# A change to a kernel

A Trainium2 kernel in raw Bass. Each change is traced through the code before it is run; then its result is given, and at the end why.

## The inputs

From the reference program:

~~~python
D_MODEL = 1024
BATCH = 1
SEQ = 256
DEPTH = 2
MLA_HEADS = 8
MLA_Q_LORA = 256
MLA_KV_LORA = 128
MLA_NOPE = 64
MLA_ROPE = 32
MLA_V = 64
MLA_WIDTH = MLA_HEADS * MLA_V
DIFF_HEADS = 4
DIFF_HEAD_DIM = 64
DIFF_WIDTH = DIFF_HEADS * 2 * DIFF_HEAD_DIM
DIFF_ROT = DIFF_HEAD_DIM // 4
ROPE_THETA = 500000.0
Q_BLOCK = 128
DEEPNORM_ALPHA = (2 * DEPTH) ** 0.25
DEEPNORM_BETA = (8 * DEPTH) ** -0.25
LN_EPS = 1e-5
RMS_EPS = 1e-6
IN_SPLITS = (MLA_Q_LORA, MLA_KV_LORA, MLA_ROPE, MLA_WIDTH,
             DIFF_WIDTH, DIFF_WIDTH, DIFF_WIDTH, DIFF_WIDTH, 2 * D_MODEL)
IN_COLS = sum(IN_SPLITS)
GRID_W = 64
CTX_LEN = 256
N_MIXERS = 2
N_HEADS = 16
N_KV_HEADS = 4
HEAD_DIM = 64
GROUP = N_HEADS // N_KV_HEADS
Q_WIDTH = N_HEADS * HEAD_DIM
KV_WIDTH = N_KV_HEADS * HEAD_DIM
WINDOW = 128
BLOCK = 128
SPAN = BLOCK + 2 * WINDOW
ROPE_BASE = 10000.0
AXIS_DIM = HEAD_DIM // 2
FOURIER_GROUPS = 4
FOURIER_GROUP_CH = D_MODEL // FOURIER_GROUPS
D_FF = 2816
N_MOD = 9
NEG_INF = -1e30
def setup_inputs(seed=0):
    out = dict(first_inputs(seed))
    for name, value in second_inputs(seed + 1).items():
        if name != "x":
            out[name + "_2"] = value
    return out
def setup_inputs(seed=0):
    import zlib
    import numpy as np
    out = dict(_drawn_inputs(seed))
    spreads = {}
    factors = {'g_q': 8.0,
     'w_q_up': 3.138,
     'g_kv': 8.0,
     'w_kv_up': 2.707,
     'diff_lambda': 3.002,
     'g_diff': 8.0,
     'w_branch_a': 2.687,
     'b_merge': 8.0,
     'mod_b_2': 4.091,
     'attn_bqkv_2': 8.0,
     'attn_sink_2': 8.0}
    for name, (base, spread) in spreads.items():
        noise = np.random.default_rng([zlib.crc32(name.encode()), seed]).standard_normal(out[name].shape)
        drawn = base * np.exp(spread * noise) if base else spread * noise
        out[name] = __import__('jax').numpy.asarray(drawn.astype(out[name].dtype))
    for name, factor in factors.items():
        out[name] = (out[name] * factor).astype(out[name].dtype)
    return out
~~~

## The kernel

This version passes the check below. Parts that the changes do not touch are left out, as marked.

~~~python
import math
from contextlib import ExitStack, contextmanager
import numpy as np
import concourse.bass as bass
from concourse import mybir
F32 = mybir.dt.float32
F32R = mybir.dt.float32r
ACT = mybir.ActivationFunctionType
ALU = mybir.AluOpType
AX = mybir.AxisListType
P = 128
TOK = 256
NT = TOK // P
D = 1024
KD = D // P
LAYERS = 2
Q_LORA, KV_LORA, ROPE = 256, 128, 32
HEADS, NOPE, DV = 8, 64, 64
QK = NOPE + ROPE
DHEADS, DD = 4, 64
DROT = DD // 4
LOW = Q_LORA + KV_LORA + ROPE
WIDE = 4608
GATE_A, Q_D, K_D, V_D, GATE_B, GATES = 0, 512, 1024, 1536, 2048, 2560
# ... lines 25 to 39 left out
MOD_COLS = N_MOD * KD
MOD_CHUNKS = N_MOD * D // 512
CTX_CHUNKS = 5 * D // 512 // LAYERS
FGROUPS, FCH = 4, 256
RAW_SLOTS = 4
PIECE = 1024
LOAD = 2 * PIECE
# ... lines 47 to 52 stand in the diff
SCORE = ["score0", "score1"]
BANKS = ACC + TURN + SCORE
DIFF_BANKS = [SCORE, ACC[2:]]
C_LAT, C_CTX, G_Q, G_KV, G_DIFF, N_SMALL = 0, KD, 2 * KD, 2 * KD + 4, 2 * KD + 6, 2 * KD + 8
class Counts:
    def __init__(self):
        self.value, self.steps = {}, {}
    def next(self, name, n=1):
        self.value[name] = self.value.get(name, 0) + n
        self.steps[name] = self.steps.get(name, 0) + n
        return self.value[name]
# ... lines 64 to 66 left out
    def loop(self, eng, times, per):
        before, steps = dict(self.value), dict(self.steps)
        with eng.Fori(0, times) as turn:
            for name, n in per.items():
                self.value[name] = before.get(name, 0) + turn * n
            yield turn
            made = {k: v - steps.get(k, 0) for k, v in self.steps.items() if v != steps.get(k, 0)}
            assert made == {k: v for k, v in per.items() if v}, f"the loop's body makes {made}, not {per}"
# ... lines 75 to 81 stand in the diff
            return scope[0].enter_context(nc.sbuf_tensor(name, shape, dt))
        def sem(name):
            return ctx.enter_context(nc.semaphore(name))
        bank = {b: ctx.enter_context(nc.psum_tensor(b, [P, 512], F32)) for b in BANKS}
        raw = sb("raw", [P, RAW_SLOTS, LOAD])
        w_hi = sb("w_hi", [P, SPLIT_SLOTS, PIECE], F32R)
        w_lo = sb("w_lo", [P, SPLIT_SLOTS, PIECE], F32R)
        x = sb("x", [P, NT, D])
        xT_hi = sb("xT_hi", [P, KD, TOK], F32R)
        xT_lo = sb("xT_lo", [P, KD, TOK], F32R)
# ... lines 92 to 101 left out
        mod_ctx = sb("mod_ctx", [P, MOD_COLS])
# ... lines 103 to 126 left out
        wide = sb("wide", [P, NT, WIDE])
        work = sb("work", [P, 3072])
        v_a = sb("v_a", [P, NT, HEADS * DV])
        qkT = sb("qkT", [P, 2 * HEADS, TOK])
# ... lines 131 to 134 left out
        low_sq = sb("low_sq", [P, 4])
# ... lines 136 to 140 left out
        diff_sq = sb("diff_sq", [P, DHEADS * NT])
# ... lines 142 to 144 left out
        k_a = work[:, 1536:3072].rearrange("p (t h n) -> p t h n", t=NT, h=HEADS)
        probs = work[:, 0:2048].rearrange("p (s n) -> p s n", s=4)
        probsT = work[:, 2048:3072].rearrange("p (s k q) -> p s k q", s=2, k=NT)
        lam_rows = work[:, 0:LAYERS * 4 * DD]
        lam_prod = work[:, 512:512 + LAYERS * 2 * DD].rearrange("p (a d) -> p a d", d=DD)
# ... lines 150 to 156 stand in the diff
        gate_row = sb("gate_row", [P, D])
        turned_more = sb("turned_more", [P, 2, 512])
        gate_diag = sb("gate_diag", [P, KD, P])
        gated = sb("gated", [P, NT, D])
# ... lines 161 to 193 left out
        moved = {b: sem(b + "_moved") for b in BANKS}
        raw_in = [sem(f"raw_in{s}") for s in range(RAW_SLOTS)]
        hi_ready = sem("hi_ready")
        lo_ready = sem("lo_ready")
        piece_done = sem("piece_done")
# ... lines 199 to 204 left out
        bias_in = sem("bias_in")
# ... lines 206 to 213 left out
        low_std = sem("low_std")
# ... lines 215 to 221 left out
        gates_ready = sem("gates_ready")
# ... lines 223 to 226 left out
        diff_std = sem("diff_std")
# ... lines 228 to 247 left out
        def _(sp):
            c = Counts()
            slot_at = [0]
            sp.dma_start(x[:], a["x"][0].rearrange("(t p) d -> p t d", p=P)).then_inc(x_in, 16)
            sp.dma_start(ident[:], a["ident"]).then_inc(x_in, 16)
            sp.dma_start(lam_rows, a["diff_lambda"].rearrange("l a d -> (l a d)").partition_broadcast(P)).then_inc(small_in, 16)
            sp.dma_start(sink[:], a["attn_sink_2"][0].partition_broadcast(P)).then_inc(small_in, 16)
# ... lines 255 to 260 left out
            ):
                sp.dma_start(small_rows[at:at + n, :], src).then_inc(small_in, 16)
            sp.dma_start(modb_rows, a["mod_b_2"].rearrange("l (v p) -> v l p", p=P)).then_inc(small_in, 16)
            def slot():
                slot_at[0] += 1
                sp.wait_ge(lo_ready, 2 * c.next("load"))
                return (slot_at[0] - 1) % RAW_SLOTS
            def load(view, src):
                s = slot()
                dst = view(raw[:, s, :])
                half = dst.shape[1] // 2
                for rows in (slice(0, half), slice(half, 2 * half)):
                    sp.dma_start(dst[:, rows, :], src[:, rows, :]).then_inc(raw_in[s], 16)
            def halves(src, n=512):
                for k in (0, 4):
                    load(lambda r: r.rearrange("p (k n) -> p k n", k=4)[:, :, 0:n], src[:, k:k + 4, :])
            w_in = a["w_in"].rearrange("l (k p) n -> l p k n", p=P)
# ... lines 278 to 281 left out
            w_out = a["w_out"].rearrange("l (k p) n -> l p k n", p=P)
            two = lambda n: lambda r: r.rearrange("p (h n) -> p h n", h=2)[:, :, 0:n]
            four = lambda r: r.rearrange("p (k n) -> p k n", k=4)
# ... lines 285 to 297 stand in the diff
                for n in range(2):
                    halves(w_out[l, :, :, n * 512:n * 512 + 512])
# ... lines 300 to 302 left out
            def ffn(l, j):
                def up(at):
                    for k in (0, 4):
                        s = slot()
                        dst = raw[:, s, :].rearrange("p (k h n) -> p k h n", k=4, h=2)
                        for h in range(2):
                            sp.dma_start(dst[:, :, h, :], w_up[l, j, :, k:k + 4, h, at]).then_inc(raw_in[s], 16)
# ... lines 310 to 333 left out
            sp.wait_ge(x_ready, 2 + 2 * LAYERS + 2 * 6)
            sp.dma_start(out[0].rearrange("(t p) d -> p t d", p=P), x[:]).then_inc(out_done, 16)
            sp.wait_ge(out_done, 16)
        @block.gpsimd
        def _(pool):
# ... lines 339 to 342 left out
            def mod_load(l, at):
                for i in range(4):
                    s = i % MOD_RING
                    pool.wait_ge(mod_step, 2 * c.next("mod load"))
                    pool.dma_start(mod_raw[:, s, :, :], w_mod[l, :, 2 * i:2 * i + 2, at]).then_inc(mod_in[s], 16)
            def mods_of(l, j):
                with c.loop(pool, 6, {"mod load": 4}) as i:
                    mod_load(l, bass.ds(i * 512 + j * (6 * 512), 512))
            def norm_rows(gamma, beta):
                pool.dma_start(ln_rows[:, 0, :], gamma.partition_broadcast(P)).then_inc(ln_in, 16)
# ... lines 353 to 364 stand in the diff
            norm_rows(a["ln_g_2"][0, 0], a["ln_b_2"][0, 0])
            mods_of(0, 2)
            mods_of(1, 0)
            pool.wait_ge(ctx_ready, 2)
            pool.dma_start(qkv_bias[:], a["attn_bqkv_2"][0].partition_broadcast(P)).then_inc(att_in, 16)
# ... lines 370 to 385 left out
        def _(pe):
            c = Counts()
            piece_at, turn_at = [0], [0]
            def piece():
                pe.wait_ge(lo_ready, c.next("piece") + RAW_PIECES)
                piece_at[0] += 1
                return (piece_at[0] - 1) % SPLIT_SLOTS
            def take(b):
                pe.wait_ge(moved[b], c.next(b))
                return bank[b]
# ... lines 396 to 403 left out
            def product(dst, xh, xl, wh, wl, start, stop):
                nc.tensor.matmul(dst, xh, wh, start=start, stop=False)
                nc.tensor.matmul(dst, xh, wl, start=False, stop=False)
                return nc.tensor.matmul(dst, xl, wh, start=False, stop=stop)
# ... lines 408 to 419 left out
            def project(banks, pieces, k0=0, n=512, after=None, xh=xT_hi, xl=xT_lo):
                dst = [take(b) for b in banks]
                for i in range(pieces):
# ... lines 423 to 432 left out
                    m.then_inc(piece_done, 1)
            def mod_sum(ctx_too):
                pe.wait_ge(mod_step, c.next("mod", 8) + 2 * MOD_RING)
                dst = take("score1")
                for i, acc in enumerate((acc_lat, acc_ctx) if ctx_too else (acc_lat,)):
                    for j in range(4):
                        m = nc.tensor.matmul(dst[:, 4 * i + j:4 * i + j + 1], acc[:, 1, j * P:j * P + P], ones[:, 0:1],
                                             start=True, stop=True)
                m.then_inc(full["score1"], 1)
# ... lines 442 to 444 left out
            dst = take(b)
            for l in range(LAYERS):
                m = nc.tensor.transpose(dst[:, l * MOD_COLS:(l + 1) * MOD_COLS], modb_rows[:, l, :],
                                        ident[0:MOD_COLS, 0:MOD_COLS])
            m.then_inc(full[b], 1)
# ... lines 450 to 467 stand in the diff
                    dst = take(b)
                    for i, f in enumerate(tiles):
# ... lines 470 to 475 left out
                for k in range(2):
                    for half in range(2):
# ... lines 478 to 481 left out
                        m.then_inc(piece_done, 1)
                dst = [take(b) for b in ACC]
                for n in range(4):
# ... lines 485 to 489 left out
                    m.then_inc(piece_done, 1)
# ... lines 491 to 525 left out
                def values(h, turned_in, v, width):
                    landed(turned_in)
                    b = ACC[h % 2]
                    dst = take(b)
                    for t in range(NT):
                        for kt in range(NT):
                            m = nc.tensor.matmul(dst[:, t * width:(t + 1) * width], probsT[:, h % 2, kt, t * P:t * P + P],
                                                 v(kt), start=kt == 0, stop=kt == NT - 1)
# ... lines 534 to 544 stand in the diff
                        head_values(h - 1)
                def diff_scores(h):
                    for m_ in range(2):
                        b = DIFF_BANKS[h % 2][m_]
                        dst = take(b)
# ... lines 550 to 557 left out
                diff_values = lambda h: values(h, turned_in[h], lambda kt: wide[:, kt, V_D + h * P:V_D + h * P + P], P)
                for h in range(DHEADS):
                    pe.wait_ge(diff_probs, c.next("probs"))
                    turned_in[h] = turn_probs(probs[:, h % 2 * 2, :])
                    if h + 2 < DHEADS:
                        diff_scores(h + 2)
# ... lines 564 to 569 stand in the diff
                             else wide[:, t, GATE_B + (k - 4) * P:GATE_B + (k - 4) * P + P])
                for n in range(2):
                    project(ACC[0:2], 2, k0=0, after=after)
# ... lines 573 to 578 left out
            def gate_rows():
                pe.wait_ge(diag_ready, c.next("diag"))
                for n in range(2):
                    b = SCORE[n]
                    nc.tensor.matmul(take(b)[:], ones[:], gate_diag[:, 4 * n:4 * n + 4, :], start=True, stop=True).then_inc(full[b], 1)
            def ffn(after, mods, then=None):
# ... lines 585 to 596 left out
                per = {"piece": 8, "acc0": 1, "acc1": 1, "acc2": 1, "acc3": 1, "turn0": 1, "turn1": 1,
# ... lines 598 to 614 left out
                for k in range(KF - 2):
# ... lines 616 to 621 left out
                    down(k, s, 1).then_inc(piece_done, 1)
                pe.wait_ge(moved[last], last_at)
                slots = [piece(), piece()]
                for n in range(2):
                    for k, s in zip((KF - 2, KF - 1), slots):
                        m = down(k, s, n)
                        if n:
                            m.then_inc(piece_done, 1)
# ... lines 630 to 729 left out
        def _(act):
            c = Counts()
            split_at, turn_at = [0], [0]
            def split(n=1):
                for _ in range(n):
                    i = split_at[0]
                    split_at[0] += 1
                    s = i // 2 % RAW_SLOTS
# ... lines 738 to 744 stand in the diff
                return bank[b]
            def products(n):
                act.wait_ge(piece_done, c.next("piece", n) + SPLIT_SLOTS)
            def step(i):
                i.then_inc(act_step, 1)
                act.wait_ge(act_step, c.next("step"))
# ... lines 751 to 760 left out
            def turn_by_feature(g, scales, place):
                src = filled(turn_bank(g))
                for i, (scale, shift) in enumerate(scales):
                    at = slice(i * TOK, i * TOK + TOK)
# ... lines 765 to 774 left out
            nc.scalar.activation(silu_c[:], cols[:, 0:2 * KD], ACT.Silu).then_inc(moved[b], 1)
# ... lines 776 to 780 left out
            def norm_root(x=x):
                for t in range(NT):
                    act.wait_ge(mean_ready, c.next("mean"))
                    step(nc.scalar.activation(squares[:, t, :], x[:, t, :], ACT.Square, bias=neg_mean[:, t:t + 1],
                                              accum_out=square_sum[:, t:t + 1]))
# ... lines 786 to 792 stand in the diff
                c.next("score1", 4)
                def chunk(banks, dst):
                    split(4)
                    products(4)
                    for t in range(NT):
                        d = dst(t)
                        nc.scalar.activation(d, bank[banks[t]][:, 0:d.shape[-1]], ACT.Copy).then_inc(moved[banks[t]], 1)
# ... lines 800 to 802 left out
                act.wait_ge(moved["acc3"], c.next("acc3 moved") + 1)
                for t in range(NT):
                    nc.scalar.activation(work[:, t * 512:t * 512 + Q_LORA], low[:, t, 0:Q_LORA], ACT.Square,
                                         accum_out=low_sq[:, t:t + 1])
                    m = nc.scalar.activation(work[:, t * 512 + Q_LORA:t * 512 + 384], low[:, t, Q_LORA:Q_LORA + KV_LORA], ACT.Square,
                                             accum_out=low_sq[:, 2 + t:3 + t])
                m.then_inc(low_sq_ready, 1)
# ... lines 810 to 817 stand in the diff
                products(4)
                for half in range(2):
                    for t in range(NT):
                        b = ACC[2 * half + t]
                        nc.scalar.activation(q_a[:, t, half * 384:half * 384 + 384], bank[b][:, 0:384], ACT.Copy).then_inc(moved[b], 1)
                split(4)
                products(4)
                for half in range(2):
                    for t in range(NT):
                        b = ACC[2 * half + t]
                        kv = bank[b][:].rearrange("p (h n) -> p h n", n=NOPE + DV)
                        nc.scalar.activation(k_a[:, t, 4 * half:4 * half + 4, 0:NOPE], kv[:, :, 0:NOPE], ACT.Copy).then_inc(kv_moved, 1)
# ... lines 830 to 837 stand in the diff
                for u in range(12):
                    b = next_turn()
                    if u % 2 == 0:
                        dst, width = (qkT[0:QK, 2 * u:2 * u + 2, :], QK) if u < 8 else (qkdT[:, 2 * (u - 8):2 * (u - 8) + 2, :], P)
# ... lines 842 to 844 left out
                def exps(b, p, h, m_, scale):
                    c.next(b)
                    for t in range(NT):
                        m = nc.scalar.activation(p[:, t * TOK:t * TOK + TOK], bank[b][:, t * TOK:t * TOK + TOK], ACT.Exp,
                                                 bias=neg_max[:, h, 2 * m_ + t:2 * m_ + t + 1], scale=scale,
                                                 accum_out=row_sum[:, h, 2 * m_ + t:2 * m_ + t + 1])
                    m.then_inc(moved[b], 1)
                for h in range(HEADS):
                    c.next(ACC[h % 2])
# ... lines 854 to 862 stand in the diff
                        exps(DIFF_BANKS[h % 2][m_], probs[:, h % 2 * 2 + m_, :], h, m_, DIFF_SCALE)
                def diff_squares(h):
                    src = filled(ACC[h % 2])
                    for t in range(NT):
                        m = nc.scalar.activation(turned[:, h % 2, t * P:t * P + P], src[:, t * P:t * P + P], ACT.Square,
                                                 accum_out=diff_sq[:, NT * h + t:NT * h + t + 1])
                    m.then_inc(diff_sq_ready, 1)
                diff_exps(0)
                diff_exps(1)
                for h in range(DHEADS):
# ... lines 873 to 878 stand in the diff
                nc.scalar.preload_act_table(ACT.Sqrt)
                inverse_root(diff_var, "diff_var", diff_inv[:], diff_std)
                turn_plain(xT_hi, range(2))
# ... lines 882 to 893 left out
            def turn_modulated(mod, j):
                act.wait_ge(moved["score1"], c.now("score1") + 1)
                scale, shift = (3 * j + 1) * KD, 3 * j * KD
# ... lines 897 to 899 left out
            def ffn(src, mods, then=None, last=False):
                nc.scalar.preload_act_table(ACT.Silu)
                def chunk(half):
                    split(4)
                    products(4)
                    for t in range(NT):
                        nc.scalar.activation(silu_g[:, half, t, :], bank[ACC[2 * half + t]][:, FC:2 * FC], ACT.Silu).then_inc(silu_done, 1)
# ... lines 907 to 911 left out
                per = {"split": 8, "raw0": 1, "raw1": 1, "raw2": 1, "raw3": 1, "piece": 8, "turn0": 1, "turn1": 1}
# ... lines 913 to 931 left out
            def attention():
# ... lines 933 to 944 left out
                def exps(h):
# ... lines 946 to 949 left out
                    nc.scalar.activation(sink_exp[:, h, :], att_neg[:, h, :], ACT.Exp, bias=sink[:, h:h + 1]).then_inc(exps_ready, 1)
# ... lines 951 to 995 left out
        def _(dve):
            c = Counts()
            split_at, turn_at = [0], [0]
            nc.vector.memset(raw[:, 0:2, :].rearrange("p s (k n) -> p s k n", k=4)[:, :, :, LOW:512], 0.0).then_inc(piece_done, SPLIT_SLOTS)
            nc.vector.memset(ones[:], 1.0).then_inc(lo_ready, RAW_PIECES)
# ... lines 1001 to 1006 left out
            nc.vector.memset(mean_factor[:], -1.0 / D)
            def split(n=1):
                for _ in range(n):
# ... lines 1010 to 1017 stand in the diff
            def filled(b):
                dve.wait_ge(full[b], c.next(b))
                return bank[b]
            def products(n):
                dve.wait_ge(piece_done, c.next("piece", n) + SPLIT_SLOTS)
# ... lines 1023 to 1027 left out
            def turn_plain(hi, lo, groups=range(4)):
                for g in groups:
                    b = turn_bank(g)
                    c.next(b)
                    dve.wait_ge(turn_hi, c.next("hi"))
                    sl = lambda r: r[:, 2 * g:2 * g + 2, :].rearrange("p k n -> p (k n)")
                    nc.vector.tensor_tensor(sl(lo), bank[b][:], sl(hi).bitcast(F32), ALU.subtract).then_inc(moved[b], 1)
            def turn_scaled_group(g, hi, lo, place):
                b = turn_bank(g)
                c.next(b)
                dve.wait_ge(turn_scaled, c.next("scaled"))
                src = place[:, 0:hi.shape[-1]]
                step(nc.vector.tensor_copy(hi, src))
                nc.vector.tensor_tensor(lo, src, hi.bitcast(F32), ALU.subtract).then_inc(moved[b], 1)
# ... lines 1042 to 1069 left out
            def layer_norm(update, scratch, x=x, ready=x_ready, rows=32, between=None):
                for t in range(NT):
                    update(t, 1)
                    nc.vector.scalar_tensor_tensor(out=neg_mean[:, t:t + 1], in0=x_sum[:, t, 0:1], scalar=x_sum[:, t, 1:2],
                                                   in1=mean_factor[:], op0=ALU.add, op1=ALU.mult).then_inc(mean_ready, 1)
                if between:
                    between()
                dve.wait_ge(ln_in, c.next("ln", rows))
                for t in range(NT):
                    dve.wait_ge(mean_ready, c.next("mean"))
                    nc.vector.scalar_tensor_tensor(out=scratch(t), in0=x[:, t, :], scalar=neg_mean[:, t:t + 1], in1=ln_rows[:, 0, :],
                                                   op0=ALU.add, op1=ALU.mult)
                    dve.wait_ge(std_ready, c.next("std"))
                    step(nc.vector.reciprocal(inv_std[:, t, 1:2], inv_std[:, t, 0:1]))
                    nc.vector.scalar_tensor_tensor(out=x[:, t, :], in0=scratch(t), scalar=inv_std[:, t, 1:2], in1=ln_rows[:, 1, :],
                                                   op0=ALU.mult, op1=ALU.add).then_inc(ready, 1)
# ... lines 1086 to 1101 left out
            def split_and_mod(n, features, ctx_too=False):
                done = 0
                for i in range(n):
                    split()
                    for k in features[done:(i + 1) * len(features) // n]:
                        mod_feature(k, ctx_too)
                    done = (i + 1) * len(features) // n
            def mod_store(l, at, ctx_too):
                src = filled("score1")
                if ctx_too:
# ... lines 1112 to 1120 stand in the diff
                                         cols[:, bass.ds(l + G_KV, 1)], diff_gain[:, bass.ds(l, 1)])):
                    nc.vector.tensor_copy(gains[:, i:i + 1], src)
                split_and_mod(8, range(8), True)
                dve.wait_ge(low_sq_ready, c.next("low_sq"))
                nc.vector.tensor_scalar(low_inv[:, 0:2], low_sq[:, 0:2], 1.0 / Q_LORA, RMS_EPS, ALU.mult, ALU.add)
                nc.vector.tensor_scalar(low_inv[:, 2:4], low_sq[:, 2:4], 1.0 / KV_LORA, RMS_EPS, ALU.mult, ALU.add).then_inc(low_var, 1)
# ... lines 1127 to 1129 left out
                dve.wait_ge(low_std, c.next("low_std"))
                step(nc.vector.reciprocal(low_inv[:], low_inv[:]))
                for t in range(NT):
                    nc.vector.tensor_scalar(low[:, t, 0:Q_LORA], low[:, t, 0:Q_LORA], low_inv[:, t:t + 1], None, ALU.mult)
                    m = nc.vector.tensor_scalar(low[:, t, Q_LORA:Q_LORA + KV_LORA], low[:, t, Q_LORA:Q_LORA + KV_LORA],
# ... lines 1135 to 1161 stand in the diff
                    if t == 0:
                        step(m)
                m.then_inc(q_ready, 1)
                dve.wait_ge(q_ready, c.next("q"))
                for t in range(NT):
                    m = nc.vector.tensor_copy(k_a[:, t, :, NOPE:QK], low[:, t, LOW - ROPE:LOW].unsqueeze(1).to_broadcast([P, HEADS, ROPE]))
                m.then_inc(k_ready, 1)
                for t in range(NT):
                    m = rotate(wide[:, t, Q_D:Q_D + 1024].rearrange("p (h n) -> p h n", n=DD)[:, :, 0:DROT], 16,
                               diff_cos[:, t, :], diff_sin[:, t, :], DROT // 2)
# ... lines 1172 to 1178 stand in the diff
                        dst, width = (qkT[0:QK, 2 * u:2 * u + 2, :], QK) if u < 8 else (qkdT[:, 2 * (u - 8):2 * (u - 8) + 2, :], P)
                        nc.vector.tensor_copy(dst.rearrange("p h n -> p (h n)"), filled(b)[0:width, :]).then_inc(moved[b], 1)
                    else:
                        c.next(b)
                scored = {}
                def maxima(h, banks, scale):
# ... lines 1185 to 1190 left out
                    nc.vector.tensor_scalar(neg_max[:, h, 0:n], row_max[:, h, 0:n], -scale, None, ALU.mult).then_inc(max_ready, 1)
# ... lines 1192 to 1194 left out
                def gate_values(h):
                    src = filled(ACC[h % 2])
                    for t in range(NT):
                        gate = wide[:, t, GATE_A + h * DV:GATE_A + h * DV + DV]
# ... lines 1199 to 1212 stand in the diff
                def gate_diff_values(h):
                    dve.wait_ge(diff_sq_ready, c.next("diff_sq"))
                    src = filled(ACC[h % 2])
                    for t in range(NT):
# ... lines 1217 to 1227 stand in the diff
                    step(nc.vector.reciprocal(row_inv[:, h, :], row_sum[:, h, :]))
                    step(nc.vector.tensor_scalar(row_inv[:, h, 2:4], row_inv[:, h, 2:4], neg_lam[:, bass.ds(l, 1)], None, ALU.mult))
                    p0, p1 = (probs[:, h % 2 * 2 + i, :].rearrange("p (t k) -> p t k", t=NT) for i in range(2))
                    for t in range(NT):
                        m = nc.vector.tensor_scalar(p0[:, t, :], p0[:, t, :], row_inv[:, h, t:t + 1], None, ALU.mult)
                    step(m)
                    for t in range(NT):
                        m = nc.vector.scalar_tensor_tensor(out=p0[:, t, :], in0=p1[:, t, :], scalar=row_inv[:, h, 2 + t:3 + t],
                                                           in1=p0[:, t, :], op0=ALU.mult, op1=ALU.add)
                    m.then_inc(diff_probs, 1)
# ... lines 1238 to 1245 stand in the diff
                nc.vector.tensor_scalar(diff_inv[:], diff_sq[:], 1.0 / (2 * DD), DIFF_EPS, ALU.mult, ALU.add).then_inc(diff_var, 1)
                dve.wait_ge(diff_std, c.next("diff_std"))
                step(nc.vector.reciprocal(diff_inv[:], diff_inv[:]))
                for h in range(DHEADS):
                    for t in range(NT):
# ... lines 1251 to 1263 stand in the diff
                        nc.vector.tensor_tensor(gate, bank[b][:], gate, ALU.mult).then_inc(moved[b], 1)
                    dve.wait_ge(moved["acc3"], c.next("acc3 moved") + 1)
                    for t in range(NT):
                        g1 = wide[:, t, GATES + n * 512:GATES + n * 512 + 512]
                        m = nc.vector.tensor_tensor(g1, g1, wide[:, t, GATES + D + n * 512:GATES + D + n * 512 + 512], ALU.add)
# ... lines 1269 to 1292 left out
            def gate_rows(mod, j, factor):
                dve.wait_ge(moved["score1"], c.now("score1") + 1)
# ... lines 1295 to 1301 left out
            def post_norm(first_half, second_half, x, ready, rows=32, between=None):
                dve.wait_ge(moved["score1"], c.now("gate"))
                def gate(t, n):
                    at, b = slice(n * 512, n * 512 + 512), ACC[2 * n + t]
                    nc.vector.tensor_tensor(gated[:, t, at], bank[b][:], gate_row[:, at], ALU.mult).then_inc(moved[b], 1)
                def add(t, n):
                    at, b = slice(n * 512, n * 512 + 512), ACC[2 * n + t]
# ... lines 1309 to 1322 left out
            def ffn(x, ready, mod, j, mods=None, rows=32, then=False):
                gate_rows(mod, j, 0.5)
                def chunk(half, features=()):
# ... lines 1326 to 1329 left out
                    for t in range(NT):
                        b = ACC[2 * half + t]
                        dve.wait_ge(silu_done, c.next("silu_done"))
                        nc.vector.tensor_tensor(hidden[:, half, t, :], bank[b][:, 0:FC], silu_g[:, half, t, :], ALU.mult).then_inc(moved[b], 1)
                def turn_hidden(k):
                    b = next_turn()
                    c.next(b)
                    dve.wait_ge(turn_hi, c.next("hi"))
                    sl = lambda r: r[:, k, :].rearrange("p k n -> p (k n)")
                    nc.vector.tensor_tensor(sl(hT_lo), bank[b][:], sl(hT_hi).bitcast(F32), ALU.subtract).then_inc(moved[b], 1)
                chunk(0)
                per = {"split": 8, "silu_done": 4, "hi": 2, "turn0": 1, "turn1": 1}
# ... lines 1342 to 1361 left out
                post_norm(lambda: dve.wait_ge(half_done, c.next("half")), lambda: products(KF), x, ready or x_ready, rows,
# ... lines 1363 to 1365 left out
            def attention():
                gate_rows(mod_lat[:, 0, :], 1, 1.0)
                dve.wait_ge(att_in, 32)
                for n in range(3):
                    split(4)
                    products(4)
                    for t in range(NT):
                        b = ACC[(0 if n % 2 == 0 else 2) + t]
                        nc.vector.tensor_tensor(qkv[:, t, n * 512:n * 512 + 512], bank[b][:], qkv_bias[:, n * 512:n * 512 + 512], ALU.add).then_inc(moved[b], 1)
# ... lines 1375 to 1401 left out
                for t in range(NT):
                    b = ACC[2 + t]
                    nc.vector.tensor_tensor(ctx_kv[:, t, :], bank[b][:], qkv_bias[:, AH * AD:], ALU.add).then_inc(moved[b], 1)
# ... lines 1405 to 1418 left out
                def maxima(h):
                    for t in range(NT):
                        b = SCORE[t]
                        nc.vector.tensor_tensor_reduce(out=att_probs[:, h % 2, t, :], in0=filled(b)[:], in1=band[:, t, :], scale=1.0,
                                                       scalar=-3.0e38, op0=ALU.add, op1=ALU.max, accum_out=att_max[:, h, t:t + 1]).then_inc(moved[b], 1)
                    dve.wait_ge(moved[SCORE[1]], c.now(SCORE[1]) + 1)
                    nc.vector.tensor_scalar(att_neg[:, h, :], att_max[:, h, :], -ATT_SCALE, neg_sink[:, h:h + 1], ALU.mult, ALU.min).then_inc(max_ready, 1)
# ... lines 1426 to 1454 left out
            def fourier():
                lat = mod_lat[:, 1, :]
                dve.wait_ge(moved["score1"], c.now("score1") + 1)
# ... lines 1458 to 1474 left out
                turn_plain(xT_hi, xT_lo)
                split(5)
                def second_half():
                    split(3)
# ... lines 1479 to 1485 stand in the diff
            attention()
            turn_modulated()
# ... lines 1488 to 1498 left out
def shape_constants():
    at = np.arange(TOK)
# ... lines 1501 to 1531 left out
~~~

## The check

Each version is built for the chip and then run in the instruction-level simulator with its race detector on. The run must end, and the outputs must be finite and agree with the reference within bounds. A version can fail by a data race, a semaphore race, a deadlock, NaN or inf, wrong values, a read of memory that it has not written, or a refusal by the build. The simulator fills memory that was never written with NaN and refuses most reads of bytes that still belong to an earlier tile.

## Change 1, to the kernel above

~~~diff
--- before.py
+++ after.py
@@ -47,6 +47,7 @@
 RAW_PIECES = 2 * RAW_SLOTS
 SPLIT_SLOTS = 4
 LEAD = SPLIT_SLOTS - 1
+LAYER_PIECES = 64
 MOD_RING = 2
 ACC = ["acc0", "acc1", "acc2", "acc3"]
 TURN = ["turn0", "turn1"]
@@ -75,7 +76,10 @@
         for name, n in per.items():
             self.value[name] = before.get(name, 0) + times * n
             self.steps[name] = steps.get(name, 0) + times * n
-def program(nc, a, out, blocks=2):
+def piece_width(i):
+    i = i % LAYER_PIECES if i < LAYER_PIECES + LEAD else 0
+    return 384 if 24 <= i < 28 else 256 if 28 <= i < 32 else PIECE
+def program(nc, a, out):
     with ExitStack() as ctx:
         scope = [ctx]
         def sb(name, shape, dt=F32):
@@ -150,7 +154,6 @@
         modb_rows = work[0:MOD_COLS, 1024:1024 + LAYERS * P].rearrange("p (l n) -> p l n", l=LAYERS)
         small_rows = work[0:N_SMALL, 1536:1536 + P]
         rot = turned[:, 0:2, 0:HEADS * ROPE]
-        gate_bias = qkT[:, 0:HEADS, :].rearrange("p h n -> p (h n)")
         second = ExitStack()
         scope[0] = second
         ctx_x = sb("ctx_x", [P, NT, D])
@@ -285,13 +288,16 @@
             with c.loop(sp, LAYERS, {"load": 32}) as l:
                 halves(w_in[l, :, :, 0:LOW], LOW)
                 halves(w_in[l, :, :, LOW:LOW + 512])
-                with c.loop(sp, 4, {"load": 4}) as it:
-                    for u in range(2):
-                        halves(w_in[l, :, :, bass.ds(it * 1024 + (LOW + Q_D + 512 * u), 512)])
+                def wide_chunks(at):
+                    with c.loop(sp, 2, {"load": 4}) as it:
+                        for u in range(2):
+                            halves(w_in[l, :, :, bass.ds(it * 1024 + (LOW + at + 512 * u), 512)])
+                wide_chunks(Q_D)
                 for k in range(2):
                     load(two(384), w_q[l, :, k])
                 for n in range(2):
                     load(two(256), w_kv[l, :, 2 * n:2 * n + 2])
+                wide_chunks(GATES)
                 for n in range(2):
                     for w in (w_ba, w_bb):
                         load(four, w[l, :, :, n * 512:n * 512 + 512])
@@ -353,12 +359,13 @@
                 pool.dma_start(ln_rows[:, 1, :], beta.partition_broadcast(P)).then_inc(ln_in, 16)
             with c.loop(pool, LAYERS, {"x": 2, "mod load": 24}) as l:
                 pool.wait_ge(x_ready, c.next("x", 2))
-                pool.dma_start(gate_bias, a["b_merge"][l].partition_broadcast(P)).then_inc(bias_in, 16)
+                for t in range(NT):
+                    pool.dma_start(wide[:, t, GATES:GATES + 2 * D], a["b_merge"][l].partition_broadcast(P)).then_inc(bias_in, 16)
                 norm_rows(a["ln_gamma"][l], a["ln_beta"][l])
-                for n in range(3):
+                for n in range(2):
                     mod_load(0, bass.ds(l * (5 * 512) + n * 512, 512))
                 mod_load(0, bass.ds(l * 512 + CTX_CHUNKS * LAYERS * 512, 512))
-                for n in range(3, 5):
+                for n in range(2, 5):
                     mod_load(0, bass.ds(l * (5 * 512) + n * 512, 512))
             pool.wait_ge(x_ready, c.next("x", 2))
             pool.dma_start(ctx_x[:], a["ctx_2"][0].rearrange("(t p) d -> p t d", p=P)).then_inc(ctx_in, 16)
@@ -450,18 +457,17 @@
             b = next_turn()
             m = nc.tensor.transpose(take(b)[:, 0:N_SMALL], small_rows, ident[0:N_SMALL, 0:N_SMALL])
             m.then_inc(full[b], 1)
-            per = {"piece": 64, "x": 2, "turn0": 16, "turn1": 16, "acc0": 16, "acc1": 16, "acc2": 12, "acc3": 12,
+            per = {"piece": 64, "x": 2, "turn0": 16, "turn1": 16, "acc0": 14, "acc1": 14, "acc2": 14, "acc3": 14,
                    "score0": 9, "score1": 15, "mod": 48, "low": 1, "q": 1, "k": 1, "rot": 1, "probs": DHEADS, "y": 1, "merged": 1}
             with c.loop(pe, LAYERS, per):
                 pe.wait_ge(x_ready, c.next("x", 2))
                 after = turn(lambda t, k: x[:, t, k * P:k * P + P])
                 project(ACC[0:2], 4, n=LOW, after=after)
                 project(ACC[2:4], 4)
-                for n in range(8):
+                for n in range(4):
                     project(ACC[n % 2 * 2:n % 2 * 2 + 2], 4)
-                    if n % 4 == 0:
+                    if n % 2 == 0:
                         mod_sum(True)
-                mod_sum(True)
                 pe.wait_ge(low_ready, c.next("low"))
                 for tiles in (range(2), range(2, 3)):
                     b = next_turn()
@@ -534,11 +540,25 @@
                     m.then_inc(full[b], 1)
                 scores(0)
                 turned_in = {}
+                def gate_pieces(h):
+                    if h % 2 == 0:
+                        for b in ACC[2:4]:
+                            take(b)
+                    for i in range(2):
+                        s = piece()
+                        for t in range(NT):
+                            for kk in range(2):
+                                k = 4 * (h % 2) + 2 * i + kk
+                                m = product(bank[ACC[2 + t]][:], xT_hi[:, k, t * P:t * P + P], xT_lo[:, k, t * P:t * P + P],
+                                            w_hi[:, s, kk * 512:kk * 512 + 512], w_lo[:, s, kk * 512:kk * 512 + 512],
+                                            k == 0, k == KD - 1)
+                        m.then_inc(piece_done, 1)
                 head_values = lambda h: values(h, turned_in[h], lambda kt: v_a[:, kt, h * DV:h * DV + DV], DV)
                 for h in range(HEADS):
                     ready = c.now(SCORE[h % 2]) + 1
                     if h + 1 < HEADS:
                         scores(h + 1)
+                    gate_pieces(h)
                     pe.wait_ge(moved[SCORE[h % 2]], ready)
                     turned_in[h] = turn_probs(probs[:, h % 4, :])
                     if h:
@@ -564,6 +584,7 @@
                     if h:
                         diff_values(h - 1)
                 diff_values(DHEADS - 1)
+                mod_sum(True)
                 landed(*ACC[0:2])
                 pe.wait_ge(y_ready, c.next("y"))
                 after = turn(lambda t, k: wide[:, t, GATE_A + k * P:GATE_A + k * P + P] if k < 4
@@ -738,7 +759,8 @@
                     if i % 2 == 0:
                         act.wait_ge(raw_in[s], 32 * c.next(f"raw{s}"))
                     act.wait_ge(piece_done, c.next("split"))
-                    nc.scalar.activation(w_hi[:, i % SPLIT_SLOTS, :], raw[:, s, i % 2 * PIECE:i % 2 * PIECE + PIECE],
+                    n = piece_width(i)
+                    nc.scalar.activation(w_hi[:, i % SPLIT_SLOTS, 0:n], raw[:, s, i % 2 * PIECE:i % 2 * PIECE + n],
                                          ACT.Copy).then_inc(hi_ready, 1)
             def filled(b):
                 act.wait_ge(full[b], c.next(b))
@@ -786,7 +808,7 @@
                     nc.scalar.activation(inv_std[:, t, 0:1], square_sum[:, t:t + 1], ACT.Sqrt, bias=eps[:], scale=1.0 / D).then_inc(std_ready, 1)
             split(LEAD)
             per = {"split": 64, "raw0": 8, "raw1": 8, "raw2": 8, "raw3": 8, "piece": 64, "step": NT,
-                   "turn0": 16, "turn1": 16, "score0": 9, "score1": 15, "acc0": 6, "acc1": 6, "acc2": 2, "acc3": 2, "acc3 moved": 12,
+                   "turn0": 16, "turn1": 16, "score0": 9, "score1": 15, "acc0": 6, "acc1": 6, "acc2": 2, "acc3": 2, "acc3 moved": 14,
                    "low_var": 1, "max": HEADS + DHEADS, "diff_var": 1, "mean": NT}
             with c.loop(act, LAYERS, per):
                 turn_plain(xT_hi)
@@ -810,8 +832,6 @@
                 inverse_root(low_var, "low_var", low_inv[:], low_std)
                 for n in range(4):
                     chunk(ACC[n % 2 * 2:n % 2 * 2 + 2], lambda t: wide[:, t, Q_D + 512 * n:Q_D + 512 * n + 512])
-                split(16)
-                c.next("piece", 16)
                 turn_by_feature(0, [(gains[:, k:k + 1], None) for k in range(2)], places[0])
                 turn_by_feature(1, [(gains[:, 2:3], None)], places[1])
                 split(4)
@@ -830,8 +850,8 @@
                         nc.scalar.activation(v_a[:, t, half * 256:half * 256 + 256].rearrange("p (h n) -> p h n", n=DV),
                                              kv[:, :, NOPE:NOPE + DV], ACT.Copy).then_inc(moved[b], 1)
                 nc.scalar.preload_act_table(ACT.Silu)
-                act.wait_ge(moved["acc3"], c.next("acc3 moved", 6) + 1)
-                c.next("acc3 moved", 5)
+                act.wait_ge(moved["acc3"], c.next("acc3 moved", 4) + 1)
+                c.next("acc3 moved", 9)
                 nc.scalar.activation(wide[:, :, GATE_A:GATE_A + 512], wide[:, :, GATE_A:GATE_A + 512], ACT.Silu)
                 nc.scalar.activation(wide[:, :, GATE_B:GATE_B + 512], wide[:, :, GATE_B:GATE_B + 512], ACT.Silu).then_inc(silu_ready, 1)
                 nc.scalar.preload_act_table(ACT.Exp)
@@ -854,9 +874,8 @@
                     c.next(next_turn())
                     act.wait_ge(max_ready, c.next("max"))
                     exps(SCORE[h % 2], probs[:, h % 4, :], h, 0, MLA_SCALE)
-                    gate = wide[:, :, GATES + h * 256:GATES + h * 256 + 256]
-                    m = nc.scalar.activation(gate, gate, ACT.Tanh, scale=0.5)
-                m.then_inc(gates_ready, 1)
+                    split(2)
+                c.next("piece", 16)
                 def diff_exps(h):
                     act.wait_ge(max_ready, c.next("max"))
                     for m_ in range(2):
@@ -873,6 +892,10 @@
                     c.next(next_turn())
                     if h + 2 < DHEADS:
                         diff_exps(h + 2)
+                    gate = wide[:, :, GATES + h * 512:GATES + h * 512 + 512]
+                    m = nc.scalar.activation(gate, gate, ACT.Tanh, scale=0.5)
+                    if h == DHEADS - 1:
+                        m.then_inc(gates_ready, 1)
                     if h:
                         diff_squares(h - 1)
                 diff_squares(DHEADS - 1)
@@ -1010,8 +1033,9 @@
                     i = split_at[0]
                     split_at[0] += 1
                     dve.wait_ge(hi_ready, c.next("split"))
-                    nc.vector.tensor_tensor(w_lo[:, i % SPLIT_SLOTS, :], raw[:, i // 2 % RAW_SLOTS, i % 2 * PIECE:i % 2 * PIECE + PIECE],
-                                            w_hi[:, i % SPLIT_SLOTS, :].bitcast(F32), ALU.subtract).then_inc(lo_ready, 1)
+                    n = piece_width(i)
+                    nc.vector.tensor_tensor(w_lo[:, i % SPLIT_SLOTS, 0:n], raw[:, i // 2 % RAW_SLOTS, i % 2 * PIECE:i % 2 * PIECE + n],
+                                            w_hi[:, i % SPLIT_SLOTS, 0:n].bitcast(F32), ALU.subtract).then_inc(lo_ready, 1)
             def step(i):
                 i.then_inc(dve_step, 1)
                 dve.wait_ge(dve_step, c.next("step"))
@@ -1112,9 +1136,9 @@
                     nc.vector.tensor_tensor(mod_ctx[:, at], src[:, 4:8], modb[:, l, at], ALU.add)
                 nc.vector.tensor_tensor(mod_lat[:, l, at], src[:, 0:4], modb[:, l, at], ALU.add).then_inc(moved["score1"], 1)
             split(LEAD)
-            per = {"split": 64, "piece": 64, "step": 50, "mod": 48, "mod_ctx": 40, "mod_in0": 12, "mod_in1": 12, "turn0": 16, "turn1": 16, "score0": 9, "score1": 15, "acc0": 6, "acc1": 6, "acc2": 2, "acc3": 2,
-                   "hi": 10, "low_sq": 1, "low_std": 1, "acc3 moved": 12, "bias": 16, "silu": 1, "gates": 1,
-                   "diff_sq": DHEADS, "diff_std": 1, "mean": NT, "std": NT, "scaled": 4, "acc2 moved": 12, "ln": 32, "q": 1}
+            per = {"split": 64, "piece": 64, "step": 52, "mod": 48, "mod_ctx": 40, "mod_in0": 12, "mod_in1": 12, "turn0": 16, "turn1": 16, "score0": 9, "score1": 15, "acc0": 6, "acc1": 6, "acc2": 2, "acc3": 2,
+                   "hi": 10, "low_sq": 1, "low_std": 1, "acc3 moved": 14, "bias": 32, "silu": 1, "gates": 1,
+                   "diff_sq": DHEADS, "diff_std": 1, "mean": NT, "std": NT, "scaled": 4, "acc2 moved": 14, "ln": 32, "q": 1}
             with c.loop(dve, LAYERS, per) as l:
                 turn_plain(xT_hi, xT_lo)
                 for i, src in enumerate((cols[:, bass.ds(2 * l + G_Q, 1)], cols[:, bass.ds(2 * l + G_Q + 1, 1)],
@@ -1135,27 +1159,18 @@
                                                 low_inv[:, 2 + t:3 + t], None, ALU.mult)
                 m.then_inc(low_ready, 1)
                 ctx_chunk = lambda n: (0, bass.ds(l * (4 * CTX_CHUNKS) + 4 * n, 4), True)
-                for n in range(4):
-                    split_and_mod(4, range(2 * n, 2 * n + 2), True)
-                    if n == 1:
-                        mod_store(*ctx_chunk(0))
-                c.next("piece", 24)
-                dve.wait_ge(bias_in, c.next("bias", 16))
-                for n in range(4):
-                    split_and_mod(4, range(2 * n, 2 * n + 2), True)
-                    products(4)
-                    for t in range(NT):
-                        b = ACC[n % 2 * 2 + t]
-                        nc.vector.tensor_tensor(wide[:, t, GATES + n * 512:GATES + n * 512 + 512], bank[b][:],
-                                                gate_bias[:, n * 512:n * 512 + 512], ALU.add).then_inc(moved[b], 1)
-                    if n == 1:
-                        mod_store(*ctx_chunk(1))
+                split_and_mod(4, range(0, 4), True)
+                split_and_mod(3, range(4, 7), True)
+                mod_store(*ctx_chunk(0))
+                split_and_mod(1, (7,), True)
+                split_and_mod(4, range(0, 4))
+                split_and_mod(3, range(4, 7))
+                mod_store(*ctx_chunk(1))
+                split_and_mod(1, (7,))
                 turn_scaled_group(0, cT_hi[:, 0:2, :].rearrange("p k n -> p (k n)"), cT_lo[:, 0:2, :].rearrange("p k n -> p (k n)"), places[0])
                 turn_scaled_group(1, cT_hi[:, 2, :], cT_lo[:, 2, :], places[1])
-                split_and_mod(4, range(0, 4))
-                mod_store(*ctx_chunk(2))
-                split_and_mod(4, range(4, 8))
-                dve.wait_ge(moved["acc3"], c.next("acc3 moved", 6) + 1)
+                split(8)
+                dve.wait_ge(moved["acc3"], c.next("acc3 moved", 4) + 1)
                 for t in range(NT):
                     m = rotate(q_a[:, t, :].rearrange("p (h n) -> p h n", n=QK)[:, :, NOPE:QK], HEADS,
                                mla_cos[:, t, :], mla_sin[:, t, :], ROPE // 2)
@@ -1172,7 +1187,6 @@
                     if t == 0:
                         step(m)
                 m.then_inc(diff_rotated, 1)
-                mod_store(0, bass.ds(l * 4 + 4 * CTX_CHUNKS * LAYERS, 4), False)
                 for u in range(12):
                     b = next_turn()
                     if u % 2:
@@ -1199,14 +1213,23 @@
                         m = nc.vector.scalar_tensor_tensor(out=gate, in0=src[:, t * DV:t * DV + DV], scalar=row_inv[:, h, t:t + 1],
                                                            in1=gate, op0=ALU.mult, op1=ALU.mult)
                     m.then_inc(moved[ACC[h % 2]], 1)
+                mod_store(0, bass.ds(l * 4 + 4 * CTX_CHUNKS * LAYERS, 4), False)
                 maxima(0, SCORE[0:1], MLA_SCALE)
                 dve.wait_ge(silu_ready, c.next("silu"))
+                dve.wait_ge(bias_in, c.next("bias", 16 * NT))
+                c.next("piece", 32)
                 for h in range(HEADS):
                     if h + 1 < HEADS:
                         maxima(h + 1, [SCORE[(h + 1) % 2]], MLA_SCALE)
+                    split_and_mod(2, (h,), True)
                     dve.wait_ge(moved[SCORE[h % 2]], scored[SCORE[h % 2], h])
                     step(nc.vector.reciprocal(row_inv[:, h, 0:NT], row_sum[:, h, 0:NT]))
                     move_probs(h)
+                    if h % 2:
+                        products(4)
+                        for t in range(NT):
+                            gate = wide[:, t, GATES + h // 2 * 512:GATES + h // 2 * 512 + 512]
+                            nc.vector.tensor_tensor(gate, bank[ACC[2 + t]][:], gate, ALU.add).then_inc(moved[ACC[2 + t]], 1)
                     if h:
                         gate_values(h - 1)
                 gate_values(HEADS - 1)
@@ -1217,11 +1240,10 @@
                         gate = wide[:, t, GATE_B + h * P:GATE_B + h * P + P]
                         m = nc.vector.tensor_tensor(gate, src[:, t * P:t * P + P], gate, ALU.mult)
                     m.then_inc(moved[ACC[h % 2]], 1)
-                c.next("acc2 moved", 7)
-                c.next("acc3 moved", 1)
+                c.next("acc2 moved", 9)
+                c.next("acc3 moved", 5)
                 maxima(0, DIFF_BANKS[0], DIFF_SCALE)
                 maxima(1, DIFF_BANKS[1], DIFF_SCALE)
-                dve.wait_ge(gates_ready, c.next("gates"))
                 for h in range(DHEADS):
                     for b in DIFF_BANKS[h % 2]:
                         dve.wait_ge(moved[b], scored[b, h])
@@ -1238,8 +1260,6 @@
                     move_probs(h)
                     if h + 2 < DHEADS:
                         maxima(h + 2, DIFF_BANKS[h % 2], DIFF_SCALE)
-                    gate = wide[:, :, GATES + h * 512:GATES + h * 512 + 512]
-                    nc.vector.tensor_scalar(gate, gate, 0.5, 0.5, ALU.mult, ALU.add)
                     if h:
                         gate_diff_values(h - 1)
                 gate_diff_values(DHEADS - 1)
@@ -1251,13 +1271,18 @@
                         y = wide[:, t, GATE_B + h * P:GATE_B + h * P + P]
                         m = nc.vector.tensor_scalar(y, y, diff_inv[:, NT * h + t:NT * h + t + 1], None, ALU.mult)
                 m.then_inc(y_ready, 1)
+                mod_store(*ctx_chunk(2))
                 turn_plain(xT_hi, xT_lo, range(2))
                 for g in range(2):
                     sl = lambda r: r[:, 4 + 2 * g:6 + 2 * g, :].rearrange("p k n -> p (k n)")
                     turn_scaled_group(2 + g, sl(xT_hi), sl(xT_lo), places[g])
-                c.next("piece", 8)
+                dve.wait_ge(gates_ready, c.next("gates"))
                 for n in range(2):
                     split_and_mod(4, range(4 * n, 4 * n + 4), True)
+                    for half in range(2):
+                        gate = wide[:, :, GATES + half * D + n * 512:GATES + half * D + n * 512 + 512]
+                        m = nc.vector.tensor_scalar(gate, gate, 0.5, 0.5, ALU.mult, ALU.add)
+                    step(m)
                     products(4)
                     for i, b in enumerate(ACC):
                         gate = wide[:, i % 2, GATES + i // 2 * D + n * 512:GATES + i // 2 * D + n * 512 + 512]
@@ -1479,7 +1504,7 @@
                     products(4)
                 post_norm(lambda: products(4), second_half, x, x_ready)
             for b in ACC[0:2]:
-                c.next(b + " moved", LAYERS * 16)
+                c.next(b + " moved", LAYERS * 14)
             turn_modulated()
             ffn(x, x_ready, mod_lat[:, 0, :], 0, mods=(0, 2), then=True)
             ffn(ctx_x, ctx_ready, mod_ctx, 0, mods=(1, 0), rows=0, then=True)
~~~

### Trace

1. The diff, hunk by hunk.
   - `LAYER_PIECES = 64` and `piece_width` set the split widths of `w_hi` and `w_lo`. `program` loses `blocks`.
   - `gate_bias` (a view of `qkT`) goes.
   - SP: the w_in gate columns load after w_q and w_kv.
   - Pool: `b_merge` goes straight into `wide[:, t, GATES:]` with two DMAs on `bias_in`. The latent-only modulation chunk moves from fourth to third.
   - PE: the projection loop has 4 trips, `gate_pieces(h)` runs in the head loop on acc2/acc3, and one `mod_sum(True)` moves behind `diff_values`. The bank counts become 14 each.
   - ACT: `split(2)` per head, Tanh in the differential loop, changed "acc3 moved" counts.
   - DVE: new order of splits, features and stores; gate additions at odd h; 0.5x+0.5 in the merge loop; "step" 52, "bias" 32, "moved" 14.

2. Do loads, splits and PE consume pieces in one order? Loads give 8 pieces (LOW, GATE_A), 16 (`wide_chunks(Q_D)`: columns 512 to 2559), 4 (w_q, indices 24 to 27), 4 (w_kv, 28 to 31), 16 (GATES, 32 to 47), then 8 and 8: 64 pieces, 32 loads. PE takes 8, 16, 8, then two per head for 8 heads, then 16. They match.

3. Does `piece_width` hold inside a hardware loop? `split_at` is 3 on entry, so the body uses i = 3..66. Index 64..66 maps to 0..2, full width, which is right for the next layer's lead. From 67 on the width is `PIECE`. Indices 24..27 get 384, the `two(384)` half; 28..31 get 256, the `two(256)` half. The PE lines for these products are partly left out, but the destinations are 384 columns for q and 512 per bank filled by four 256-column pieces for kv.

4. Split totals. ACT: 3 + 24 + 8 = 35 before the heads, +16 = 51, +16 in the remaining phases = 67. DVE: 3 + 8 + 8 + 8 = 27, `split(8)` gives 35, heads 51, merge 59, output 67. "piece" on DVE: 32 + 4·4 + 8 + 8 = 64. The per-body constants hold.

5. Can the head loop deadlock? Split number n on ACT needs n−4 pieces done. At h=0, splits 36 and 37 need pieces 32 and 33. Piece 33 is the first of `gate_pieces(0)`, whose lo half was split before the loop (35 exist), and PE issues it before waiting for `moved[SCORE[0]]`. At h=1, splits 38, 39 need 34, 35; `gate_pieces(1)` uses 35, 36, already split at h=0. At h=7, splits 50, 51 need 46, 47; `gate_pieces(7)` uses 47, 48, available since 49 are split by then. DVE at h first runs `maxima(h + 1)`, which needs `scores(h+1)`, issued ahead of `gate_pieces(h)`. No cycle.

6. Are acc2/acc3 free? `gate_pieces(2)` takes them after DVE's additions at h=1. That DVE turn needs `turn_probs(1)` and pieces 33 to 36, all earlier on PE. `products(4)` there waits for piece_done 36+4, so the accumulation with `k == 0` start and `k == KD - 1` stop is complete. Head values use acc0/acc1, so the group left open between an even and an odd head is not cleared: the Trainium skill's PSUM page confines `first_mm` to its own bank. Takes of acc2: 1+2+2+4+2+2+1 = 14; acc0: 1+2+2+4+2+2+1 = 14.

7. "acc3 moved": after kv, the value is initial 1 + GATE_A 1 + two chunks + q + kv = 6. ACT's count is 1+4 = 5, plus 1 = 6. It then adds 9, total 14. DVE has the same 4, and its 4+5 against the former 6+1 adds two, as the real count does (12 incl. the initial one at the merge, formerly 10). acc2 likewise goes 7 to 9.

8. Bias bytes. Who writes GATES before the read? The Pool DMAs, two × 16, and DVE waits `c.next("bias", 16 * NT)` = 32, the full count of both. Could the second layer's DMA hit gates still in use? It waits for two `x_ready` increments, which follow output projection and layer norm, hence all readers of the merged gates. `places[0]` is not printed; in the former order it was written after GATES held live values, so it does not lie there.

9. Modulation. Pool order: c0, c1, latent, c2, c3, c4. DVE features: c0 (8, True), c1 (4+3+1, True), latent (4+3+1, False), c2 one per head (True; `split_and_mod(2, (h,), True)` emits it on its second split), c3 in the merge, c4 in the output phase. PE sums read `acc[:, 1, :]`; the body of `mod_feature` is left out. Every store, whose `filled("score1")` proves the sum done, precedes the next chunk's feature 7: c0 and c1 by the explicit 3+1 splits, latent before head 0, c2 before the merge. Features 0 to 3 already ran ahead of a store before the change. Features 4 to 6 running before the store newly depend on how `mod_feature` picks its half: if only feature 7 writes half 1 they are clean. Features 1 and 3 formerly preceded the store too, so alternating halves would already have raced; that supports a write by 7 alone.

10. Do those sums deadlock? c1's sum stands after pieces 17 to 20 on PE. DVE reaches c1 feature 7 at split 19, then splits 20 before anything that needs that sum. Store c1 comes after split 26, which needs piece 22 done; PE's project n=3 does it after the sum. Its lo pieces 21 and 22 are ready. Closes.

11. score1 bookkeeping. ACT still runs `c.next("score1", 4)` though only three sums now precede the heads. Is a wait too high by one? ACT's `exps` only counts and waits on `max_ready`. The next possible `filled` on score1 is in the y turn, after PE's moved `mod_sum(True)`, where the total is right again. On DVE, stores occur as latent, scores, c2, matching PE if the unseen latent sum stands ahead of `scores(0)`; the old DVE store before the u loop required that.

12. Tanh. ACT reads gates after `diff_exps(0)` waited for the ninth `max_ready`, which DVE increments behind all four gate additions on its in-order queue. Four slices of 512 cover 2048. `gates_ready` rises once, and DVE waits before scaling. Each merge trip's `step(m)` fences the scaling, two more steps: 50 to 52. The Trainium skill's ScalarE page puts tanh in the exp set, so the table choice is no hazard.

13. xT now lives through the heads. The next printed writes of `xT_hi`/`xT_lo` are the y turns, behind `landed` and `y_ready`. Whether `qkdT` or `cT_hi` share bytes with it is left out; both are named apart from it and no printed line shows an overlap.

14. Post-loop: `LAYERS * 14` equals the takes of acc0 and acc1 counted in step 6.

15. No fault was found. The riskiest access is `gate_pieces` into acc2/acc3 during the heads, closed by `take(b)` at even h and `products(4)` at odd h. The remaining risk lies in unprinted bodies (`mod_feature`, aliases of xT). The forecast is a pass.

Verdict before the run: it passes the check (chance of passing: 83 in 100).

### Result

The version passed the check.

## Why change 1 passed

A near version deadlocked:

~~~text
DeadlockException: Deadlock detected!
simulate(): machine quiescent with 46 timeline(s) still parked — deadlock:
  core 0 I-10616: parked on SemWait { wait: SyncWait { sync_type: semaphore, id: 108, ant_name: Some("acc0_moved"), wait_mode: sem_ge_imm, wait_value: Some(40), wait_reg: None }, receive_overhead_ns: 7 }
  core 0 I-12297: parked on SemWait { wait: SyncWait { sync_type: semaphore, id: 121, ant_name: Some("lo_ready"), wait_mode: sem_ge_reg, wait_value: None, wait_reg: Some("SP_tmp_674") }, receive_overhead_ns: 0 }
[cut]
~~~

From that version to this one:

~~~diff
--- before.py
+++ after.py
@@ -1505,5 +1505,5 @@
                 post_norm(lambda: products(4), second_half, x, x_ready)
             for b in ACC[0:2]:
-                c.next(b + " moved", LAYERS * 16)
+                c.next(b + " moved", LAYERS * 14)
             turn_modulated()
             ffn(x, x_ready, mod_lat[:, 0, :], 0, mods=(0, 2), then=True)
~~~

The easiest place to break is the hand-kept count of bank releases after the layer loop. Moving the gate products out of the eight-chunk projection loop and into `gate_pieces` on acc2/acc3 changes each bank's takes per layer.

For acc0 they are 1 (LOW) + 2 (four wide chunks) + 2 (q, kv) + 4 (heads) + 2 (differential heads) + 2 (merge) + 1 (output) = 14, where the loop constants had 16. acc1 is the same. So `c.next(b + " moved", LAYERS * 14)` starts the later waits from 28 releases, which matches the semaphore apart from its initial increment.

The near version differs only in `LAYERS * 16`, giving 32. Every later wait built on that counter then asks for 4 releases too many. Its run stopped with I-10616 parked on `acc0_moved` at 40; the surplus implies that 36 was meant. I-12297, SP's wait on `lo_ready`, is likely a consequence, since loads need splits that no longer advance. The line that issues the wait for 40 is left out.

The rule comes from the code and the message: an absolute wait must not ask for more than the increments that really occur.

On a chip. No chip run of this version is shown, and a pass in the simulator leaves that open.

The trace in hindsight. The forecast was right. Step 14, resting on the count in step 6, decided the place where the near version hung: both acc0 and acc1 come to 14 takes. Step 14 cites step 6 for acc1, but step 6 wrote out only acc2 and acc0; acc1's 14 follows because the layer loop takes it as often as acc0.
Step 3 is false in "512 per bank filled by four 256-column pieces": a bank holds four heads × 128 = 512 columns, so two pieces fill it, and four fill the whole 1024-column kv width.
Step 9 rested on the unprinted `mod_feature`, step 11 partly on an unseen latent sum, and steps 8 and 13 on inference about unprinted buffers. The pass settles those doubts for the checker only. Step 15 named `gate_pieces` as the riskiest access; the near version's break was in the count.

To carry over. When work moves to other PSUM banks inside a loop, recount each bank's takes per trip, and carry the result into every hand-written counter advance, including those after the loop that seed later absolute waits.
